# Decode attention over the paged cache: loading pages two keys to a partition, with the matching later-key sums and value products

A Trainium2 kernel in raw Bass, reviewed for correctness before it was run.

## The reference

~~~python
import jax, jax.numpy as jnp
from jax import lax
import numpy as np
D_MODEL = 1024
BATCH = 1
SEQ = 512
DEPTH = 1
DEC_BATCH = 8
DEC_SEQ = 1
PAST_LEN = 4096
PAGE_SIZE = 128
SB_HEADS = 8
SB_HEAD_DIM = 64
SB_WIDTH = SB_HEADS * SB_HEAD_DIM
SB_BLOCK = 128
SB_BIAS_HI = -2.0
SB_BIAS_LO = -10.0
GLA_HEADS = 4
GLA_DK = 64
GLA_DV = 128
GLA_KW = GLA_HEADS * GLA_DK
GLA_VW = GLA_HEADS * GLA_DV
GLA_GATE_RANK = 16
GLA_GATE_TAU = 16.0
GLA_CHUNK = 64
PEER_HEADS = 8
PEER_N_KEYS = 128
PEER_N_EXPERTS = PEER_N_KEYS * PEER_N_KEYS
PEER_TOPK = 16
PEER_QDIM = 256
PEER_HALF = PEER_QDIM // 2
PEER_BLOCK = 256
PLE_DIM = 256
RMS_EPS = 1e-6
_IN_SIZES = (SB_WIDTH, SB_WIDTH, SB_WIDTH,
             GLA_KW, GLA_KW, GLA_VW, GLA_VW,
             GLA_GATE_RANK,
             D_MODEL, D_MODEL)
IN_COLS = sum(_IN_SIZES)
_IN_SPLITS = tuple(int(s) for s in np.cumsum(_IN_SIZES)[:-1])
kernel_name = 'hybrid_stickbreak_gla_peer_step'
def rmsnorm(x, g):
    xf = x.astype(jnp.float32)
    y = xf * lax.rsqrt(jnp.mean(xf * xf, axis=-1, keepdims=True) + RMS_EPS)
    return (y * g.astype(jnp.float32)).astype(x.dtype)
def sb_attend(q, k_segs, v_segs, q_off, k_pos, bias):
    b, tq, h, d = q.shape
    qb = min(SB_BLOCK, tq)
    nq = -(-tq // qb)
    qp = jnp.pad(q, ((0, 0), (0, nq * qb - tq), (0, 0), (0, 0)))
    q_blocks = qp.reshape(b, nq, qb, h, d).transpose(1, 0, 2, 3, 4)
    pos_blocks = (q_off + jnp.arange(nq * qb)).reshape(nq, qb)
    split_pts = [int(s) for s in np.cumsum([kk.shape[1] for kk in k_segs])[:-1]]
    scale = d ** -0.5
    bias_f = bias.astype(jnp.float32)[None, :, None, None]
    def one_block(args):
        qblk, pblk = args
        z = jnp.concatenate([jnp.einsum('bqhd,bkhd->bhqk', qblk, kk) for kk in k_segs],
                            axis=-1).astype(jnp.float32) * scale + bias_f
        mask = k_pos[None, :] < pblk[:, None]
        log_beta = jax.nn.log_sigmoid(z)
        log_keep = jnp.where(mask, jax.nn.log_sigmoid(-z), 0.0)
        later = lax.cumsum(log_keep, axis=3, reverse=True) - log_keep
        w = jnp.where(mask, jnp.exp(log_beta + later), 0.0).astype(qblk.dtype)
        ws = jnp.split(w, split_pts, axis=-1)
        return sum(jnp.einsum('bhqk,bkhd->bqhd', wi, vi) for wi, vi in zip(ws, v_segs))
    out = lax.map(one_block, (q_blocks, pos_blocks))
    return out.transpose(1, 0, 2, 3, 4).reshape(b, nq * qb, h, d)[:, :tq]
def gla_scan(q, k, v, log_a, s0):
    b, t, h, dk = q.shape
    dv = v.shape[-1]
    c = min(GLA_CHUNK, t)
    n = -(-t // c)
    pad = ((0, 0), (0, n * c - t), (0, 0), (0, 0))
    def blocks(a):
        a = jnp.pad(a.astype(jnp.float32), pad)
        return a.reshape(b, n, c, h, a.shape[-1]).transpose(1, 0, 3, 2, 4)
    causal = jnp.tril(jnp.ones((c, c), dtype=bool))
    def step(s, inp):
        qc, kc, vc, ac = inp
        cum = jnp.cumsum(ac, axis=2)
        o = jnp.einsum('bhtd,bhde->bhte', qc * jnp.exp(cum), s)
        diff = jnp.where(causal[:, :, None], cum[:, :, :, None, :] - cum[:, :, None, :, :], -jnp.inf)
        scores = jnp.einsum('bhtd,bhtsd,bhsd->bhts', qc, jnp.exp(diff), kc)
        o = o + jnp.einsum('bhts,bhse->bhte', scores, vc)
        last = cum[:, :, -1:, :]
        s = jnp.exp(last[:, :, 0, :])[..., None] * s + jnp.einsum('bhsd,bhse->bhde', kc * jnp.exp(last - cum), vc)
        return s, o
    s_fin, o = lax.scan(step, s0.astype(jnp.float32), (blocks(q), blocks(k), blocks(v), blocks(log_a)))
    o = o.transpose(1, 0, 3, 2, 4).reshape(b, n * c, h, dv)[:, :t]
    return o.astype(v.dtype), s_fin
def peer(x, w_q, sub_keys, expert_u, expert_v):
    t, d = x.shape
    blk = min(PEER_BLOCK, t)
    nb = -(-t // blk)
    xb = jnp.pad(x, ((0, nb * blk - t), (0, 0))).reshape(nb, blk, d)
    def one_block(xc):
        q = (xc @ w_q).reshape(blk, PEER_HEADS, 2, PEER_HALF)
        s = jnp.einsum('thcd,hcnd->thcn', q, sub_keys).astype(jnp.float32)
        s1, i1 = lax.top_k(s[:, :, 0], PEER_TOPK)
        s2, i2 = lax.top_k(s[:, :, 1], PEER_TOPK)
        cand = (s1[..., :, None] + s2[..., None, :]).reshape(blk, PEER_HEADS, PEER_TOPK * PEER_TOPK)
        top_s, top_c = lax.top_k(cand, PEER_TOPK)
        e = (jnp.take_along_axis(i1, top_c // PEER_TOPK, axis=-1) * PEER_N_KEYS
             + jnp.take_along_axis(i2, top_c % PEER_TOPK, axis=-1))
        g = jax.nn.softmax(top_s, axis=-1)
        act = jax.nn.gelu(jnp.einsum('td,thkd->thk', xc, expert_u[e]).astype(jnp.float32), approximate=False)
        return jnp.einsum('thk,thkd->td', (g * act).astype(xc.dtype), expert_v[e])
    y = lax.map(one_block, xb)
    return y.reshape(nb * blk, d)[:t]
def trunk_layer(h, p, q_off, past_k, past_v, s0, norm1_g, w_in, b_gate, qa_norm_g, ka_norm_g, sb_bias,
                w_alpha, b_alpha, ob_norm_g, w_up_a, w_up_b, w_o, norm2_g, w_peer_q, peer_sub_keys,
                expert_u, expert_v, norm3_g, w_ple, w_ple_gate):
    bsz, t, _ = h.shape
    xn = rmsnorm(h, norm1_g)
    z = xn @ w_in
    qa, ka, va, qb, kb, vb, rb, ab, gza, gzb = jnp.split(z, _IN_SPLITS, axis=-1)
    qa = rmsnorm(qa.reshape(bsz, t, SB_HEADS, SB_HEAD_DIM), qa_norm_g)
    ka = rmsnorm(ka.reshape(bsz, t, SB_HEADS, SB_HEAD_DIM), ka_norm_g)
    va = va.reshape(bsz, t, SB_HEADS, SB_HEAD_DIM)
    new_pos = q_off + jnp.arange(t)
    if past_k is None:
        k_segs, v_segs, k_pos = (ka,), (va,), new_pos
    else:
        k_segs, v_segs = (past_k, ka), (past_v, va)
        k_pos = jnp.concatenate([jnp.arange(past_k.shape[1]), new_pos])
    ya = sb_attend(qa, k_segs, v_segs, q_off, k_pos, sb_bias).reshape(bsz, t, SB_WIDTH)
    qb = qb.reshape(bsz, t, GLA_HEADS, GLA_DK) * (GLA_DK ** -0.5)
    kb = kb.reshape(bsz, t, GLA_HEADS, GLA_DK)
    vb = vb.reshape(bsz, t, GLA_HEADS, GLA_DV)
    log_a = (jax.nn.log_sigmoid((ab @ w_alpha + b_alpha).astype(jnp.float32)) / GLA_GATE_TAU
             ).reshape(bsz, t, GLA_HEADS, GLA_DK)
    ob, s_new = gla_scan(qb, kb, vb, log_a, s0)
    yb = rmsnorm(ob, ob_norm_g).reshape(bsz, t, GLA_VW) * jax.nn.silu(rb)
    ga = jax.nn.sigmoid(gza + b_gate[0])
    gb = jax.nn.sigmoid(gzb + b_gate[1])
    h = h + (ga * (ya @ w_up_a) + gb * (yb @ w_up_b)) @ w_o
    h = h + peer(rmsnorm(h, norm2_g).reshape(bsz * t, D_MODEL), w_peer_q, peer_sub_keys,
                 expert_u, expert_v).reshape(bsz, t, D_MODEL)
    h = h + (p @ w_ple) * jax.nn.sigmoid(rmsnorm(h, norm3_g) @ w_ple_gate)
    return h, ka, va, s_new
def setup_inputs(seed: int = 0) -> dict:
    key = jax.random.key(seed)
    ks = jax.random.split(key, 32)
    f = jnp.float32
    n_pages = PAST_LEN // PAGE_SIZE
    n_used = DEC_BATCH * n_pages
    n_pool = n_used + n_used // 4
    def nrm(k, shape, scale):
        return jax.random.normal(k, shape, f) * scale
    def gain(k, shape):
        return 1.0 + 0.02 * jax.random.normal(k, shape, f)
    page_table = jax.random.permutation(ks[7], n_pool)[:n_used].reshape(DEC_BATCH, n_pages).astype(jnp.int32)
    sb_bias = (jnp.linspace(SB_BIAS_HI, SB_BIAS_LO, SB_HEADS, dtype=f)[None, :]
               + nrm(ks[27], (DEPTH, SB_HEADS), 0.1))
    return {
        'x_prompt': nrm(ks[0], (BATCH, SEQ, D_MODEL), 1.0),
        'x_sample': nrm(ks[1], (DEC_BATCH, DEC_SEQ, D_MODEL), 1.0),
        'p_prompt': nrm(ks[2], (DEPTH, BATCH, SEQ, PLE_DIM), 1.0),
        'p_sample': nrm(ks[3], (DEPTH, DEC_BATCH, DEC_SEQ, PLE_DIM), 1.0),
        'cache_k': nrm(ks[4], (DEPTH, n_pool, PAGE_SIZE, SB_HEADS, SB_HEAD_DIM), 1.0),
        'cache_v': nrm(ks[5], (DEPTH, n_pool, PAGE_SIZE, SB_HEADS, SB_HEAD_DIM), 1.0),
        'state_gla': nrm(ks[6], (DEPTH, DEC_BATCH, GLA_HEADS, GLA_DK, GLA_DV), 0.3),
        'page_table': page_table,
        'norm1_g': gain(ks[8], (DEPTH, D_MODEL)),
        'w_in': nrm(ks[9], (DEPTH, D_MODEL, IN_COLS), D_MODEL ** -0.5),
        'b_gate': nrm(ks[10], (DEPTH, 2, D_MODEL), 0.1),
        'qa_norm_g': gain(ks[11], (DEPTH, SB_HEAD_DIM)),
        'ka_norm_g': gain(ks[12], (DEPTH, SB_HEAD_DIM)),
        'sb_bias': sb_bias,
        'w_alpha': nrm(ks[13], (DEPTH, GLA_GATE_RANK, GLA_KW), GLA_GATE_RANK ** -0.5),
        'b_alpha': nrm(ks[14], (DEPTH, GLA_KW), 0.1),
        'ob_norm_g': gain(ks[15], (DEPTH, GLA_DV)),
        'w_up_a': nrm(ks[16], (DEPTH, SB_WIDTH, D_MODEL), SB_WIDTH ** -0.5),
        'w_up_b': nrm(ks[17], (DEPTH, GLA_VW, D_MODEL), GLA_VW ** -0.5),
        'w_o': nrm(ks[18], (DEPTH, D_MODEL, D_MODEL), D_MODEL ** -0.5),
        'norm2_g': gain(ks[19], (DEPTH, D_MODEL)),
        'w_peer_q': nrm(ks[20], (DEPTH, D_MODEL, PEER_HEADS * PEER_QDIM), D_MODEL ** -0.5),
        'peer_sub_keys': nrm(ks[21], (DEPTH, PEER_HEADS, 2, PEER_N_KEYS, PEER_HALF), PEER_HALF ** -0.5),
        'expert_u': nrm(ks[22], (DEPTH, PEER_N_EXPERTS, D_MODEL), D_MODEL ** -0.5),
        'expert_v': nrm(ks[23], (DEPTH, PEER_N_EXPERTS, D_MODEL), 0.25),
        'norm3_g': gain(ks[24], (DEPTH, D_MODEL)),
        'w_ple': nrm(ks[25], (DEPTH, PLE_DIM, D_MODEL), PLE_DIM ** -0.5),
        'w_ple_gate': nrm(ks[26], (DEPTH, D_MODEL, D_MODEL), D_MODEL ** -0.5),
    }
def reference(x_prompt, x_sample, p_prompt, p_sample, cache_k, cache_v, state_gla, page_table,
              norm1_g, w_in, b_gate, qa_norm_g, ka_norm_g, sb_bias, w_alpha, b_alpha, ob_norm_g, w_up_a,
              w_up_b, w_o, norm2_g, w_peer_q, peer_sub_keys, expert_u, expert_v, norm3_g, w_ple, w_ple_gate):
    dec_b, n_pages = page_table.shape
    past_len = n_pages * PAGE_SIZE
    hp, hs = x_prompt, x_sample
    kp_l, vp_l, sp_l, ks_l, vs_l, ss_l = [], [], [], [], [], []
    for i in range(DEPTH):
        lw = (norm1_g[i], w_in[i], b_gate[i], qa_norm_g[i], ka_norm_g[i], sb_bias[i], w_alpha[i], b_alpha[i],
              ob_norm_g[i], w_up_a[i], w_up_b[i], w_o[i], norm2_g[i], w_peer_q[i], peer_sub_keys[i],
              expert_u[i], expert_v[i], norm3_g[i], w_ple[i], w_ple_gate[i])
        s0 = jnp.zeros((hp.shape[0], GLA_HEADS, GLA_DK, GLA_DV), jnp.float32)
        hp, kp, vp, sp = trunk_layer(hp, p_prompt[i], 0, None, None, s0, *lw)
        past_k = cache_k[i][page_table].reshape(dec_b, past_len, SB_HEADS, SB_HEAD_DIM)
        past_v = cache_v[i][page_table].reshape(dec_b, past_len, SB_HEADS, SB_HEAD_DIM)
        hs, ksn, vsn, ssn = trunk_layer(hs, p_sample[i], past_len, past_k, past_v, state_gla[i], *lw)
        kp_l.append(kp); vp_l.append(vp); sp_l.append(sp)
        ks_l.append(ksn); vs_l.append(vsn); ss_l.append(ssn)
    return (hp, hs, jnp.stack(kp_l), jnp.stack(vp_l), jnp.stack(sp_l),
            jnp.stack(ks_l), jnp.stack(vs_l), jnp.stack(ss_l))
_drawn_inputs = setup_inputs
def setup_inputs(seed=0):
    import zlib
    import numpy as np
    out = dict(_drawn_inputs(seed))
    spreads = {}
    factors = {'b_gate': 3.259,
     'qa_norm_g': 8.0,
     'ka_norm_g': 3.092,
     'ob_norm_g': 3.773,
     'norm2_g': 3.327,
     'norm3_g': 177.901}
    for name, (base, spread) in spreads.items():
        noise = np.random.default_rng([zlib.crc32(name.encode()), seed]).standard_normal(out[name].shape)
        drawn = base * np.exp(spread * noise) if base else spread * noise
        out[name] = __import__('jax').numpy.asarray(drawn.astype(out[name].dtype))
    for name, factor in factors.items():
        out[name] = (out[name] * factor).astype(out[name].dtype)
    return out
~~~

## The kernel before

This version passed the check below.

Parts that the change does not touch are left out, as marked.

~~~python
from contextlib import ExitStack
import numpy as np
import concourse.bass as bass
from concourse import mybir
F32 = mybir.dt.float32
U32 = mybir.dt.uint32
I32 = mybir.dt.int32
ALU = mybir.AluOpType
ACT = mybir.ActivationFunctionType
AX = mybir.AxisListType
P = 128
D = 1024
KD = D // P
SEQ = 512
NB = 8
T = SEQ + NB
HALF = T // 2
HALVES = ((0, HALF), (HALF, T))
NT = SEQ // P
ROWS = [P] * NT + [NB]
PASS_COLS = ((0, 2 * P), (2 * P, T))
PASS_TILES = ((0, 1), (2, 3, NT))
H = 8
HD = 64
GH = 4
GDK, GDV = 64, 128
CHUNK = 64
NCH = SEQ // CHUNK
RANK = 16
TAU = 16.0
PAGES = 32
PAGE_ROW = H * HD
PAGE_COLS = 32
PH = 8
NKEYS = 128
TOPK = 16
SEL = PH * TOPK
PLE = 256
EPS = 1e-6
NEG = -1e30
LOWEST = -3.0e38
HP = P // 2
QUAD = 4
K_QUADS = 3
RING_K = QUAD * K_QUADS
RING_V = 8
HALF_V = RING_V // 2
V_ROUNDS = PAGES // RING_V
V_EARLY = 5
V_FIRST = V_EARLY * PAGES
V_BANK = (7, 0, 0, 0, 2, 0, 2, 0)
V_NEXT = (False, True, True, True, True, True, False, False)
V_AFTER = {2: 2, 3: 3, 5: 4, 6: 5, 7: 6}
KEYS_BANK = (6, 1, 1, 1)
Z_BANKS = ((2, 3, 4), (5, 6, 7))
Y_BANK = 1
Z_PARTS = (((0, 0),), ((1, 0), (3, 384)), ((2, 0),))
Z_AT = {0: 0, 1: 512, 3: 896, 2: 1024}
Z_COLS = 1280
BEHIND_AT = {0: 512, 1: 768}
FOLD_AT = {1: 1, 4: 2}
PAGES_BESIDE = {0: 2, 1: 2, 3: 0, 2: 0}
HALF_HD = 32
V_IN_HEADS = (((1, 7),), ((2, 0), (2, 1), (2, 2)), ((2, 3), (2, 4)), ((2, 5), (2, 6), (2, 7)), ((3, 0), (3, 1)),
              ((3, 2), (3, 3)), ((3, 4), (3, 5)), ((3, 6), (3, 7)))
HEAD_KEYS = (4, 3, 3, 3, 3, 3, 3, 2)
SPREAD_SAMPLES, SPREAD_BANKS = 4, (6, 7, 4, 5)
FIRST_KEYS = 4
EARLY_KEYS = (3, 3, 3, 13)
GATE_KEYS = (4, 4, 4, 4, 4, 4, 2, 0)
V_IN_GATES = {4: ((4, 0), (4, 1)), 5: ((4, 2), (4, 3)), 6: ((4, 4), (4, 5)), 7: ((4, 6), (4, 7))}
V_IN_WO = {0: ((5, 0),), 1: ((5, 1), (5, 2)), 2: ((5, 3), (5, 4)), 3: ((5, 5), (5, 6)), 4: ((5, 7),),
           5: ((6, 0), (6, 1)), 6: ((6, 2), (6, 3)), 7: ((6, 4), (6, 5))}
V_IN_PQ = {0: (6, 6), 1: (7, 0), 2: (7, 2), 3: (7, 4), 4: (7, 6)}
FOLD_WO = {2: 4, 6: 5}
FOLD_PQ = {3: 6, 5: 7}
FIRST_QUERIES, FIRST_LISTS = 10, 7
QUERIES_AT = ({-1: 9, 0: 10, 1: 11, 3: 12, 4: 13, 5: 14, 6: 15},
              {g: j for j, g in enumerate((49, 50, 51, 52, 55, 56, 57, 58, 61, 62, 63, 64, 67, 68, 69, 70))})
LISTS_AT = ({0: 7, 3: 8, 4: 9, 5: 10, 6: 11, 9: 12, 10: 13, 11: 14, 12: 15},
            {g + 3: j for g, j in QUERIES_AT[1].items()})
PAIRS_AT = {(0, 1): 1, (0, 2): 7, (0, 3): 13, (1, 0): 17, (1, 1): 23, (1, 2): 29, (1, 3): 35,
            (2, 0): 56, (2, 1): 62, (2, 2): 68, (2, 3): 74, (3, 0): 78, (3, 1): 82, (3, 2): 86, (3, 3): 90}
PASS_AT = 11
EMBED_AT = (76, 89, 102)
SAMPLE_ROUND = 16
SAMPLES_AT = 92
QUARTERS_STEP, EMBEDDINGS_STEP = 24, 24
QUARTER = 256
SAMPLE_LISTS_AT = 77
PAIR_SLOTS = 32
HEAD_SLOTS = PAIR_SLOTS // 2
RING_W = 3
RING_G = 8
RING_S = 4
ROUNDS = SEL // RING_G
STEPS = 2 * ROUNDS
S_QA, S_KA, S_QB, S_KB, S_VA, S_VB, S_RB, S_GA, S_GB = 0, 4, 8, 10, 12, 16, 20, 24, 32
S_UP, S_WO, S_PQ, S_END = 40, 48, 56, 72
FRONT = (*range(S_QA, S_KA), *range(S_QB, S_VA), *range(S_VB, S_RB), *range(S_VA, S_VB), *range(S_KA, S_QB), *range(S_RB, S_GA))
FRONT_USES, PASS_USES, RB_USES = len(FRONT), 48, 4
RB_AT = 7
def rounds_of(t):
    return ROUNDS + 1 if t == NT - 1 else ROUNDS
def is_sample_round(t, i):
    return t == NT - 1 and i == SAMPLE_ROUND
def first_slot(t, i):
    return RING_G * i
def pass_use(p):
    return FRONT_USES + (PASS_USES + RB_USES) * p
def rb_use(m):
    return FRONT_USES + PASS_USES + m
def gate_use(p, m, u):
    return pass_use(p) + 3 * m + u
def up_use(p, m):
    return pass_use(p) + 3 * m + 2
def wo_use(p, i):
    return pass_use(p) + 24 + i
def pq_use(p, j):
    return pass_use(p) + 32 + j
CONSTS = {}
def _consts():
    i, j = np.arange(P)[:, None], np.arange(P)[None, :]
    pieces = [
        ("ident", i == j),
        ("mean_head", (i // HD == j // HD) / float(HD)),
        ("neg_tri", -1.0 * (i >= j)),
        ("neg_mask", NEG * (i >= j)),
        ("keep_mask", i < j),
        ("gla_mask", (i <= j) & (i // CHUNK == j // CHUNK)),
        ("page_reset", np.broadcast_to(np.arange(512) % PAGES != 0, (P, 512))),
        ("ident64", i % HP == j[:, 0:HP]),
        ("iota16", np.broadcast_to(np.arange(TOPK), (P, TOPK))),
        ("sample_of", np.arange(P)[:, None] // (P // NB) == np.arange(NB)[None, :]),
        ("own_head", i[:, 0:1] % PAGE_COLS == np.arange(H)[None, :]),
        ("mean_model", np.full((P, 1), 1.0 / D)),
        ("mean_gdv", np.full((P, 1), 1.0 / GDV)),
        ("neg_one", np.full((P, 1), -1.0)),
        ("zero", np.zeros((P, 1))),
        ("eps", np.full((P, 1), EPS)),
        ("one", np.ones((P, 1))),
        ("chunk_reset", np.broadcast_to(np.arange(SEQ) % CHUNK != 0, (P, SEQ))),
    ]
    at = 0
    for name, a in pieces:
        CONSTS[name] = (at, at + a.shape[1])
        at += a.shape[1]
    return np.concatenate([np.asarray(a, np.float32) for _, a in pieces], axis=1)
N_CONST = _consts().shape[1] - SEQ
V_G1, V_QG, V_KG, V_BA, V_BG, V_OG, N_VEC = 0, 8, 9, 10, 12, 28, 29
class Steps:
    def __init__(self, eng, own):
        self.eng, self.own, self.count, self.last = eng, own, {}, None
    def also(self, op, *args, signal=None, **kw):
        sem = signal if signal is not None else self.own
        key = sem.name
        self.count[key] = self.count.get(key, 0) + 1
        op(*args, **kw).then_inc(sem, 1)
        self.last = (sem, self.count[key])
    def settle(self):
        if self.last is not None:
# ... lines 162 to 171 left out
def build(nc, A):
    with ExitStack() as ctx:
        COLS = 53200
        arena = ctx.enter_context(nc.sbuf_tensor("arena", [P, COLS], F32))
        bank = [ctx.enter_context(nc.psum_tensor(f"bank{i}", [P, 512], F32))[:, :] for i in range(8)]
        def sem(name):
            return ctx.enter_context(nc.semaphore(name))
# ... lines 179 to 202 left out
        back4, end_back4 = lay(zone4, [
            ("xsw", 2 * D), ("expert_sw", 2 * SEL), ("gate_sw", 2 * SEL), ("diag", RING_G * HP), ("gring", RING_G * 2 * D)])
        assert back4["diag"][1] <= zone4 + NB * PAGE_ROW
        assert end_back4 <= end4 <= COLS, (end_back4, end4)
        tail, end_tail = lay(kept["wring"][0], [("ple_w", 2 * D), ("xn3T", D)])
        assert end_tail <= kept["wring"][1]
        maps = {}
        for m in (kept, first, later, front2, back2, front3, front4, back4, tail):
            maps.update(m)
        def view(name):
            a, b = maps[name]
            return arena[:, a:b]
        def cst(name):
            a, b = CONSTS[name]
            return arena[:, maps["consts"][0] + a:maps["consts"][0] + b]
        vecs = view("vecs")
        ident = cst("ident")
        wring = view("wring").rearrange("p (s c) -> p s c", s=RING_W)
        qk = view("qk").rearrange("p (m t) -> p m t", m=8)
# ... lines 222 to 235 left out
        tmp = arena[:, tmp_at:end1]
        assert tmp_at >= maps["kt"][0]
        xn = view("xn").rearrange("p (m t) -> p m t", m=8)
        srb = view("srb").rearrange("p (m t) -> p m t", m=4)
        chunk_reset = arena[:, zone3:zone3 + SEQ]
        kdr = view("kdr").rearrange("p (t m c) -> p t m c", t=NT, m=2)
        kd = view("ob")[:, 0:2 * SEQ].rearrange("p (m t) -> p m t", m=2)
        ob = view("ob").rearrange("p (m t) -> p m t", m=4)
        yaT = arena[:, zone3:zone3 + 4 * T].rearrange("p (m t) -> p m t", m=4)
        xT = view("xT").rearrange("p (m t) -> p m t", m=8)
        qbc = view("xT")[:, 0:NB * PAGE_ROW].rearrange("p (b c) -> p b c", b=NB)
        zs = view("zs")
        part_l, part_sum = view("part")[:, 0:512], view("part")[:, 512:1024]
        kring = view("kring").rearrange("p (s c) -> p s c", s=RING_K)
        vring = view("vring").rearrange("p (s c) -> p s c", s=RING_V)
        qa_sq = view("vring")[:, 0:2 * T].rearrange("p (u t) -> p u t", u=2)
        qa_std = view("vring")[:, 2 * T:6 * T].rearrange("p (u t) -> p u t", u=4)
        la = view("la").rearrange("p (m t) -> p m t", m=2)
        abT = view("abT")
        v_own = [view("abT")[:, 0:512], view("la")[:, 0:512]]
        page_table = view("pt").bitcast(I32)
        abw = view("abw").rearrange("p (k c) -> p k c", k=KD)
        q_rows, q_gain, q_dump = (view("part")[:, P * n:P * n + P] for n in range(3))
        q_root = view("part")[:, 3 * P:3 * P + 2]
        last_q_weights = view("zs")[:, 1024:2048]
        head_part = lambda u: slice(HD * u, HD * u + HD)
        alw = view("alw")
        v_cols = view("v_cols").rearrange("p (m b) -> p m b", m=4)
# ... lines 264 to 335 left out
        scratch_s = nc.dram_tensor("scratch_scores", (NB, 16 * NKEYS), F32, kind="Internal").ap()
        scratch_v = nc.dram_tensor("scratch_best", (NB, 16 * TOPK), F32, kind="Internal").ap()
        scratch_i = nc.dram_tensor("scratch_places", (NB, 16 * TOPK), U32, kind="Internal").ap()
        scratch_e = nc.dram_tensor("scratch_expert", (NB, SEL), U32, kind="Internal").ap()
        scratch_g = nc.dram_tensor("scratch_gate", (NB, SEL), F32, kind="Internal").ap()
        scratch_x = nc.dram_tensor("scratch_x", (NB, D), F32, kind="Internal").ap()
# ... lines 342 to 351 left out
        AB_ITEM = len(items)
# ... lines 353 to 355 left out
        ALPHA_ITEM = len(items)
        items += [("alpha", m, half) for m in range(2) for half in range(2)]
        VB_ITEM = len(items)
# ... lines 359 to 361 left out
        LATE_ITEM = len(items)
# ... lines 363 to 367 left out
        N_ITEMS = len(items)
# ... lines 369 to 431 left out
            if m < 32:
                half, q = divmod(m - 24, 4)
                return (kstep, 6 + 6 * p + 3 * half + q + 1) if q < 3 else (wo_ready, (2 * (half + 1), 4 + 3 * (half + 1))[p])
            return pq_ready, 16 * p + m - 32 + 1
        def gates_before(p):
            return (16 + RB_USES) * p
        def page_numbers(engine, first, count):
            return nc.values_load_multi_w_load_instructions(
                page_table[0:1, first:first + count], engines=[engine], min_val=0, max_val=A["cache_k"].shape[0] - 1,
                skip_runtime_bounds_check_because="the entries of the page table are pages of the cache")[1]
        def item_bank(i):
            return bank[i % 6] if i < LATE_ITEM else bank[4 + i % 2]
        def value_slot(n):
            if n < V_FIRST:
                return vring[:, n % RING_V], v_early[n % RING_V], 16 * (n // RING_V + 1)
            i, s = divmod(n - V_FIRST, RING_K + RING_V)
            slot = kring[:, s] if s < RING_K else vring[:, s - RING_K]
            return slot, v_wide[s // HALF_V], 16 * HALF_V * (i + 1)
        block = ctx.enter_context(nc.Block())
        @block.sync
        def _(sp):
            def stream(a, b):
                for n in range(a, b):
                    if n >= RING_W:
                        sp.wait_ge(*slot_free(n - RING_W))
                    sp.dma_start(wring[:, n % RING_W], A["w_stream"][stream_tile(n)]).then_inc(w_in_slot[n % RING_W], 16)
            for k in range(4):
                sp.dma_start(xT[:, 2 * k:2 * k + 2], A["xT"][:, 2 * k:2 * k + 2]).then_inc(x_landed[k], 16)
                if k == 0:
                    sp.dma_start(vecs[:, 0:N_VEC], A["vecs"]).then_inc(vecs_landed, 16)
# ... lines 462 to 469 left out
            sp.dma_start(bias_row, A["sb_bias"].partition_broadcast(P)).then_inc(wab_landed, 16)
            sp.wait_ge(qb_ready, 2)
            stream(3, 8)
            sp.dma_start(chunk_reset, A["consts"][:, N_CONST:N_CONST + SEQ]).then_inc(reset_landed, 16)
            stream(8, 16)
            sp.wait_ge(table_landed, 16)
            read_numbers = {}
            def early_pages(first, end):
                for n in range(first, end):
                    if n % RING_V == 0:
                        read_numbers[n // RING_V] = page_numbers(mybir.EngineType.SP, n, RING_V)
                    page, s = read_numbers[n // RING_V][n % RING_V], n % RING_V
                    sp.wait_ge(v_free, n + 1)
                    sp.dma_start(vring[:, s, :], A["cache_v"][bass.ds(page, 1)].rearrange("a p n -> (a p) n")).then_inc(v_early[s], 16)
            early_pages(0, RING_V)
            stream(16, 21)
            sp.wait_ge(proj_taken, LATE_ITEM)
            sp.wait_ge(vs_taken, 2)
            sp.dma_start(A["new_v"][0:SEQ].rearrange("(t p) c -> p t c", p=P), vab[:, 0:NT, 0:512]).then_inc(out_done, 16)
            sp.dma_start(A["new_v"][SEQ:T], vab[0:NB, NT, 0:512]).then_inc(out_done, 16)
            sp.wait_ge(sc_ready, 4)
            sp.dma_start(sstate, A["state"]).then_inc(state_landed, 16)
            stream(21, 22)
            early_pages(RING_V, RING_V + HALF_V)
            stream(22, 23)
            early_pages(RING_V + HALF_V, 2 * RING_V)
            stream(23, FRONT_USES)
            sp.wait_ge(states_done, 2)
# ... lines 498 to 510 left out
            sp.dma_start(h1A, A["x_rows"][0:2 * P].rearrange("(t p) c -> p t c", p=P)).then_inc(rows_landed, 16)
            early_pages(6 * RING_V, 4 * PAGES + RING_V)
            for m in range(8):
                stream(gate_use(0, m, 0) + RING_W, gate_use(0, m, 0) + 2 * RING_W)
# ... lines 515 to 519 left out
                elif 4 <= m < 7:
                    early_pages(4 * PAGES + (m - 3) * RING_V, 4 * PAGES + (m - 2) * RING_V)
            stream(wo_use(0, 3), pq_use(0, 3))
            def other_rows(t):
# ... lines 524 to 533 left out
            def other_first_lists():
                slots = slice(0, HEAD_SLOTS)
                sp.wait_ge(first_ready, 1)
                for to, of in both_halves:
                    sp.dma_start(expert_sw[to, 0, slots], expert[of, 0, slots]).then_inc(first_lists, 16)
                    sp.dma_start(gate_sw[to, 0, slots], gate[of, 0, slots]).then_inc(first_lists, 16)
            sp.wait_ge(k_sum, K_QUADS + NB * PAGES // QUAD)
            sp.wait_ge(xn2_ready, 2)
            other_rows(0)
# ... lines 543 to 607 left out
            def put_rows(t):
                sp.wait_ge(y_out, t + 1)
                R = ROWS[t]
# ... lines 611 to 623 left out
            for c2 in range(2):
                cols = slice(512 * c2, 512 * c2 + 512)
                sp.wait_ge(y_out, (NT - 1) + c2 + 1)
                sp.dma_start(A["y"][(NT - 1) * P:NT * P, cols], h1row(NT - 1)[:, cols]).then_inc(out_done, 16)
            sp.wait_ge(y_out, NT + 2)
            for q in range(4):
                sp.dma_start(A["y"][SEQ:T, chunk(q)], h1_quarters[group(q)]).then_inc(out_done, 16)
            sp.wait_ge(out_done, 16 * 14)
        @block.gpsimd
        def _(pool):
            c = Steps(pool, pool_steps)
            pool.memset(mean_column, 1.0 / D).then_inc(front_set, 1)
            pool.memset(eps_column, EPS).then_inc(front_set, 1)
            pool.memset(view("abw"), 0.0).then_inc(front_set, 1)
            pool.memset(alw, 0.0).then_inc(front_set, 1)
            pool.memset(xs_pad, 0.0).then_inc(front_set, 1)
            pool.dma_start(page_table[0:1, :], A["page_table"]).then_inc(table_landed, 16)
            pool.wait_ge(table_landed, 16)
            def load_page(slot, cache, landed, page):
                pool.dma_start(slot, cache[bass.ds(page, 1)].rearrange("a p n -> (a p) n")).then_inc(landed, 16)
            for n in range(NB * PAGES // QUAD):
                if n % 2 == 0:
                    pages = page_numbers(mybir.EngineType.Pool, n * QUAD, 2 * QUAD)
                i = n % K_QUADS
                pool.wait_ge(k_sum, n + 1)
                for u in range(QUAD):
                    load_page(kring[:, QUAD * i + u], A["cache_k"], k_landed[i], pages[QUAD * (n % 2) + QUAD - 1 - u])
            following = page_numbers(mybir.EngineType.Pool, V_FIRST, RING_V)
            for i in range(V_FIRST // RING_V, NB * PAGES // RING_V):
                pages = following
                if i + 1 < NB * PAGES // RING_V:
                    following = page_numbers(mybir.EngineType.Pool, (i + 1) * RING_V, RING_V)
                for s in range(RING_V):
                    n = i * RING_V + s
                    slot, landed, _ = value_slot(n)
                    if n < V_FIRST + RING_K:
                        pool.wait_ge(k_sum, K_QUADS + NB * PAGES // QUAD)
                    elif n < V_FIRST + RING_K + RING_V:
                        pool.wait_ge(v_free, RING_V + n - RING_K - RING_V + 1)
                    else:
                        pool.wait_ge(v_wide_free, n - V_FIRST - RING_K - RING_V + 1)
                    load_page(slot, A["cache_v"], landed, pages[s])
            pool.wait_ge(v_done, NB)
            pool.wait_ge(y_taken, 5)
            for t in range(NT):
                for i in range(rounds_of(t)):
                    for s in ((0, 2, 4, 6, 1, 3, 5, 7) if t == i == 0 else range(RING_G)):
                        samples = is_sample_round(t, i)
                        pair, slot = divmod(first_slot(t, i) + s, PAIR_SLOTS)
                        if samples and s == 0:
                            pool.wait_ge(sample_in, 16 * (NB + 2))
                        elif t == pair == 0 and slot < HEAD_SLOTS:
                            if slot == 0:
                                pool.wait_ge(first_ready, 1)
                            elif slot == 1:
                                pool.wait_ge(first_lists, 64)
                        elif t == pair == 0 and slot == HEAD_SLOTS:
                            pool.wait_ge(sel_ready, 1)
                        elif t == pair == 0 and slot == HEAD_SLOTS + 1:
                            pool.wait_ge(lists_landed[0], 64)
                        elif not samples and slot == 0:
                            pool.wait_ge(sel_ready, 4 * t + pair + 1)
                        elif not samples and slot == 1:
                            pool.wait_ge(lists_landed[t % 2], 64 * (4 * (t // 2) + pair + 1))
                        if s % 2 == 0:
                            pool.wait_ge(g_used, t * 64 + i * 4 + s // 2 + 1)
                        if samples:
                            rows = sidx[:, s:s + 1]
                        else:
                            rows = (expert_sw[:, t % 2] if s % 2 else expert[:, t])[:, first_slot(t, i) + s:first_slot(t, i) + s + 1]
                        pool.indirect_dma_start(gring[:, s, :], None, A["experts"],
                                                bass.IndirectOffsetOnAxis(ap=rows, axis=0)).then_inc(g_landed[s], 16)
        @block.scalar
        def _(act):
            c = Steps(act, act_steps)
            A_ = nc.scalar.activation
# ... lines 700 to 702 left out
            act.wait_ge(front_set, 2)
            logs_and_exps = lambda: act.preload_act_table_set("natural_log_exp_and_others")
            def inverse_root(out, mean, signal):
                c.also(A_, out, mean, ACT.Ln, bias=eps_column)
# ... lines 707 to 1023 left out
            def h2_root(t):
                R = ROWS[t]
# ... lines 1026 to 1030 left out
            def x3_half(t, c2):
                R = ROWS[t]
# ... lines 1033 to 1039 left out
            def ple_sigmoid_half(t, c2):
                R = ROWS[t]
# ... lines 1042 to 1140 left out
        def _(dve):
            c = Steps(dve, dve_steps)
            V = nc.vector
# ... lines 1144 to 1171 left out
            def multiply_keys(n):
                i, b = n % K_QUADS, n // (PAGES // QUAD)
                if n % (SPREAD_SAMPLES * PAGES // QUAD) == 0:
                    dve.wait_ge(qb_taken, 1 + 4 * (b // SPREAD_SAMPLES + 1))
                dve.wait_ge(k_landed[i], 16 * QUAD * (n // K_QUADS + 1))
                four = kring[:, QUAD * i:QUAD * i + QUAD]
                V.tensor_tensor(four, four, qbc[:, b:b + 1, :].to_broadcast([P, QUAD, PAGE_ROW]), ALU.mult).then_inc(k_mul, 1)
            def sum_heads(n):
                i, b, first = n % K_QUADS, n // (PAGES // QUAD), PAGES - QUAD - QUAD * (n % (PAGES // QUAD))
                dve.wait_ge(k_mul, n + 1)
                V.tensor_reduce(z4[:, b:b + 1, first:first + QUAD, :].rearrange("p a c h -> p (a c) h"),
                                kring[:, QUAD * i:QUAD * i + QUAD].rearrange("p u (h d) -> p u h d", d=HD), AX.X, ALU.add).then_inc(k_sum, 1)
            def keys(steps):
                for step in range(key_steps[0], key_steps[0] + steps):
# ... lines 1186 to 1191 left out
                return zs[:, 512 * q:512 * q + 512]
            def scores_bias(q):
                dve.wait_ge(k_sum, K_QUADS + 2 * PAGES // QUAD * (q + 1))
                if q >= 1:
                    dve.wait_ge(dec_z, q)
                zb3 = two_samples(q).rearrange("p (b h g) -> p b h g", b=2, h=H)
                brow = bias_row.rearrange("p (b h g) -> p b h g", b=1, g=1).to_broadcast([P, 2, H, PAGES])
                c.also(V.tensor_tensor, zb3, zb3, brow, ALU.add)
                c.then(absolute, part_l, two_samples(q), signal=zb_ready)
            def scores_softplus(q):
                dve.wait_ge(dec_l, q + 1)
                c.also(V.scalar_tensor_tensor, out=part_l, in0=two_samples(q), scalar=0.0, in1=part_l, op0=ALU.max, op1=ALU.add)
                c.then(V.tensor_tensor_scan, part_sum, cst("page_reset"), part_l, 0.0, ALU.mult, ALU.add, signal=dec_sp)
            def scores_argument(q):
                dve.wait_ge(dec_z, q + 1)
                c.also(V.tensor_tensor, two_samples(q), two_samples(q), bank[KEYS_BANK[q]][:, :], ALU.add, signal=dec_arg)
            def own_heads(b):
                if b < V_EARLY:
                    dve.wait_ge(v_free, RING_V + (b + 1) * PAGES)
                else:
                    dve.wait_ge(v_wide_free, (b - V_EARLY + 1) * PAGES)
                if b >= 2:
                    dve.wait_ge(v_done, b - 1)
                own = cst("own_head").rearrange("p (h o) -> p h o", o=1).to_broadcast([P, H, HD])
                by_head = lambda x: x.rearrange("p (h d) -> p h d", d=HD)
                c.also(V.tensor_tensor, by_head(v_own[b % 2]), by_head(bank[V_BANK[b]][:, :]), own, ALU.mult, signal=v_masked)
            keys(FIRST_KEYS)
            for j in range(4):
                head_norm(j)
                if j == 3:
                    c.settle()
                    dve.sem_inc(v_free, RING_V)
                keys(EARLY_KEYS[j])
            dve.wait_ge(wab_landed, 96)
# ... lines 1226 to 1233 left out
            for m in range(2):
                c.also(V.tensor_tensor_scan, cum[:, m], chunk_reset, la[:, m, 0:SEQ], 0.0, ALU.mult, ALU.add)
            c.settle()
            chunks = lambda x: x.rearrange("p m (c i) -> p (m c) i", i=CHUNK)
            ch = chunks(cum)
            c.also(V.tensor_tensor, chunks(kt), ch, ch[:, :, CHUNK // 2 - 1:CHUNK // 2].to_broadcast([P, 2 * NCH, CHUNK]), ALU.subtract)
            c.also(V.tensor_tensor, chunks(kd), ch[:, :, CHUNK - 1:CHUNK].to_broadcast([P, 2 * NCH, CHUNK]), ch, ALU.subtract, signal=la_in)
            keys(4)
            dve.wait_ge(gla_e, 6)
# ... lines 1243 to 1248 left out
            keys(12)
            mask4 = cst("gla_mask").rearrange("p (a c) -> p a c", a=1).to_broadcast([P, 4, P])
            def gla_masks(u):
                for par in range(2):
# ... lines 1253 to 1342 left out
            def add_rows(p, half):
                dve.wait_ge(rows_landed, 16 if p == 0 else 48)
                for n, t in enumerate(PASS_TILES[p]):
                    R = ROWS[t]
# ... lines 1347 to 1349 left out
            def second_norm(p):
                dve.wait_ge(second_landed, 32)
                for t in PASS_TILES[p]:
                    R = ROWS[t]
# ... lines 1354 to 1375 left out
            FIRST_HALF, LAST_HALF, ALL = slice(0, PH // 2), slice(PH // 2, PH), slice(0, PH)
            def select_lists(t, heads):
                R = ROWS[t]
# ... lines 1379 to 1385 left out
            def select_best(t, heads):
                R = ROWS[t]
                each = range(heads.start, heads.stop)
                two_best([cand[0:R, h % 4] for h in each], [top[0:R, 0, h] for h in each], [top_u[0:R, 2, h] for h in each])
            def select_places(t, heads, done):
                R = ROWS[t]
# ... lines 1392 to 1401 left out
            def select_keys(t, part, heads):
                R = ROWS[t]
# ... lines 1404 to 1491 left out
            def third_norm(t):
                R = ROWS[t]
# ... lines 1494 to 1497 left out
            def embed(t):
                R = ROWS[t]
# ... lines 1500 to 1608 left out
        def _(pe):
# ... lines 1610 to 1644 left out
            def head_means(j):
# ... lines 1646 to 1651 left out
                for half, (a, b) in enumerate(HALVES):
                    mm(bank[6 + half][:, 0:HALF], cst("mean_head"), sq[:, a:b], start=True, stop=True).then_inc(qkmean, 1)
            def key_mean(j, half):
                a, b = HALVES[half]
                pe.wait_ge(qksq, 2 * (j + 1))
                pe.wait_ge(qkstd, 2 * j + half)
                mm(bank[6][:, 0:HALF], cst("mean_head"), ob_tmp[:, (j - 4) % 3, a:b], start=True, stop=True).then_inc(qkmean, 1)
            def sample_queries():
                pe.wait_ge(qb_ready, 1)
# ... lines 1661 to 1701 left out
            for a, b in HALVES:
                out = item(made_items[0])[:, 0:HALF]
                made_items[0] += 1
                for k in range(KD):
                    rows = slice(32 * (k % 4), 32 * (k % 4) + 32)
                    last = mm(out[rows], abw[:, k], xn[:, k, a:b], start=(k < 4), stop=(k >= 4), skip_group_check=True)
                last.then_inc(proj_ready, 1)
            for j in range(2, 4):
# ... lines 1710 to 1715 left out
            def fold_samples(n):
                i = VB_ITEM + 5 * n + 4
                pe.wait_ge(proj_taken, i + 1)
                if n == 0:
                    pe.wait_ge(qb_taken, 1)
                    pe.wait_ge(qkstd, 8)
                mm(bank[6 + n][0:NB, :], cst("own_head"), vs_sums[n], start=True, stop=True).then_inc(vs_ready, 1)
            pe.wait_ge(xn_ready, KD + 1)
            for s0 in (S_VB, S_VA):
                for q in range(4):
# ... lines 1726 to 1733 left out
                    if q % 2 == 1:
                        out = item(made_items[0] + NT) if q == 1 else bank[(made_items[0] + NT) % 6]
                        for k in range(2 * q - 2, 2 * q + 2):
                            rows = slice(32 * (k % 4), 32 * (k % 4) + 32)
                            wk = weights(FRONT.index(s0 + k // 2)).rearrange("p (k c) -> p k c", k=2)[:, k % 2]
                            last = mm(out[rows], xs_pad[:, k], wk, start=(k < 4), stop=(k >= 4), skip_group_check=True)
                            if k in (2 * q - 1, 3):
                                last.then_inc(kstep, 1)
                            elif k == KD - 1:
                                last.then_inc(proj_ready, 1)
                    if s0 == S_VA and q == 0:
                        fold_samples(0)
                made_items[0] += 5
            def later_keys(q):
                pe.wait_ge(dec_sp, q + 1)
                late = lambda x: x.rearrange("p (r g) -> p r g", g=PAGES)
                out = bank[KEYS_BANK[q]][:, :]
                mm(out, cst("neg_tri"), part_l, start=True, stop=True)
                mm(late(out)[:, :, 1:PAGES], wide("neg_one"), late(part_sum)[:, :, 0:PAGES - 1],
                   start=False, stop=True, skip_group_check=True).then_inc(dec_z, 1)
            w4 = zs.rearrange("p (b h g) -> p b g h", b=NB, h=H)
            zrow = cst("zero").to_broadcast([P, 512])
            def v_page(b, n, group):
                slot, landed, count = value_slot(b * PAGES + n)
                pe.wait_ge(landed, count)
                at = PAGE_COLS * group
                mm(bank[V_BANK[b]][at:at + H, :], w4[:, b, PAGES - 1 - n], slot, start=False, stop=True,
                   skip_group_check=True).then_inc(v_free if b < V_EARLY else v_wide_free, 1)
            def v_half(b, half):
                if half == 0:
                    pe.wait_ge(dec_w, b // 2 + 1)
                    if b in V_AFTER:
                        pe.wait_ge(v_taken, V_AFTER[b])
                    else:
                        mm(bank[V_BANK[b]][:, :], wide("zero"), zrow, start=True, stop=True)
                for s in range(HALF_V):
                    v_page(b, half * HALF_V + s, s)
            def v_halves(b, first, end):
                for half in range(first, end):
                    v_half(b, half)
            def v_fold(b):
                pe.wait_ge(v_masked, b + 1)
                for m in range(4):
                    last = mm(bank[V_BANK[b]][:, m:m + 1], v_own[b % 2][:, m * P:m * P + P], cst("one"), start=True, stop=True)
                last.then_inc(v_done, 1)
            pe.wait_ge(proj_taken, LATE_ITEM)
            pe.wait_ge(gla_in, 1)
            for m in range(2):
                for t in range(NT):
                    last = tr(bank[m][:, t * P:t * P + P], kd[:, m, t * P:t * P + P], ident)
                last.then_inc(kd_tr, 1)
            fold_samples(1)
            pe.wait_ge(gla_in, 3)
            qrow = lambda par: slice(64 * par, 64 * par + 64)
            def gla_scores(u):
                if u == 1:
                    pe.wait_ge(o_taken, 2)
                for tt in range(2):
                    for m in range(2):
                        t = slice((2 * u + tt) * P, (2 * u + tt) * P + P)
                        for par in range(2):
                            last = mm(bank[2 + par][:, (2 * tt + m) * P:(2 * tt + m) * P + P], kt[qrow(par), m, t], qt[qrow(par), m, t],
                                      start=True, stop=True)
                            if tt == 1 and m == 1:
                                last.then_inc(sc_ready, 1)
            def gla_updates(u):
# ... lines 1800 to 1813 left out
            def gla_rows(u):
                pe.wait_ge(sc_done, 2 * u + 2)
                pe.wait_ge(states_done, u + 1)
                for tt in range(2):
                    for m in range(2):
# ... lines 1819 to 1823 left out
                        for c2 in range(2):
                            for par in range(2):
# ... lines 1826 to 1828 left out
                                if tt == 1 and m == 1 and c2 == 1:
                                    last.then_inc(o_ready, 1)
            def late(n):
                if n < 8:
                    project_half(S_KA + n // 2, n % 2)
                else:
                    project_half(S_RB + n - 8, 0, PASS_COLS[0])
            def sample_values(b):
# ... lines 1837 to 1839 left out
                elif b >= 2:
                    pe.wait_ge(vb_taken, b - 1)
                mm(bank[b % 2][:, :], ident[0:NB, b:b + 1].to_broadcast([NB, P]), vab[0:NB, NT, 512:1024], start=True, stop=True).then_inc(vb_ready, 1)
            gla_scores(0)
            late(0)
# ... lines 1845 to 1889 left out
            for h in range(GH):
# ... lines 1891 to 1893 left out
                for half, (a, b) in enumerate(HALVES):
                    mm(bank[4 + half][:, 0:HALF], wide("mean_gdv"), ob_tmp[:, h % 3, a:b], start=True, stop=True).then_inc(ob_mean, 1)
                v_half(1, h)
            pe.wait_ge(qk_done, 8)
# ... lines 1898 to 1900 left out
            def head_scores(h):
                m, rows = h // 2, qrow(h % 2)
                for j, parts in enumerate(Z_PARTS):
# ... lines 1904 to 1907 left out
                    mask = cst("neg_mask").rearrange("p (a c) -> p a c", a=1).to_broadcast([P, len(parts), P])
                    mm(blocks, ident, mask, start=False, stop=True, skip_group_check=True).then_inc(z_ready, 1)
            def head_sums(h):
                at = 2 * Z_COLS * (h % 2) + Z_COLS
# ... lines 1912 to 2022 left out
            def x2_transposes(t):
                R = ROWS[t]
# ... lines 2025 to 2089 left out
            def x3_transposes(t):
                R = ROWS[t]
# ... lines 2092 to 2101 left out
            def ple_piece(t, c2, part):
                R = ROWS[t]
                _, columns, _, banks = end_buffers(t)
                pe.wait_ge(x3t_taken, 2 * t + part + 1)
                for k in range(4 * part, 4 * part + 4):
                    last = mm(bank[banks[c2]][0:R, :], columns[:, k, 0:R], wpg(k)[:, 512 * c2:512 * c2 + 512], start=(k == 0), stop=(k == KD - 1))
# ... lines 2108 to 2112 left out
            def ple_embedding(t):
                R = ROWS[t]
                banks = embedding_banks(t)
                for c2 in range(2):
                    for k in range(2):
                        last = mm(bank[banks[c2]][0:R, :], pT[:, k, t * P:t * P + R], ple_w[:, k, 512 * c2:512 * c2 + 512], start=(k == 0), stop=(k == 1))
                    last.then_inc(ple_ready, 1)
            def expert_values(g, start=False):
                for c2 in range(2):
                    cols = slice(D + 512 * c2, D + 512 * c2 + 512)
# ... lines 2123 to 2210 left out
def kernel(x_prompt, x_sample, p_prompt, p_sample, cache_k, cache_v, state_gla, page_table, norm1_g, w_in, b_gate,
# ... lines 2212 to 2232 left out
    vecs = np.concatenate([
        col(n(norm1_g)[0]), np.tile(n(qa_norm_g)[0], 2)[:, None], np.tile(n(ka_norm_g)[0], 2)[:, None],
# ... lines 2235 to 2261 left out
    for name, a in feeds.items():
        arrays[name + "_in"] = np.ascontiguousarray(a)
        aps[name] = nc.dram_tensor(name + "_in", a.shape, mybir.dt.from_np(a.dtype), kind="ExternalInput").ap()
    for name, shape in outs.items():
        aps[name] = nc.dram_tensor(name + "_out", shape, F32, kind="ExternalOutput").ap()
# ... lines 2267 to 2276 left out
~~~

## The change

Each cache page is fetched as 64 partitions holding two consecutive keys each, so every descriptor moves 4 KiB instead of 2 KiB. Two pages then fill the two halves of a pair of ring slots. Slot parity becomes the key's place within its partition, so the softplus values are first added in pairs and scanned over 16 page pairs per row. The later-key sums come from three matmuls: a triangular one on the pair sums, an identity one that gives the odd key back its even neighbour, and one with minus ones for the later page pairs.

~~~diff
--- before.py
+++ after.py
@@ -117,8 +117,10 @@
 def wo_use(p, i):
     return pass_use(p) + 24 + i
 def pq_use(p, j):
     return pass_use(p) + 32 + j
+PAIR_COLS = 2 * H * PAGES // 2
+PAIR_ROWS = (slice(0, HP), slice(HP, P))
 CONSTS = {}
 def _consts():
     i, j = np.arange(P)[:, None], np.arange(P)[None, :]
     pieces = [
@@ -127,9 +129,9 @@
         ("neg_tri", -1.0 * (i >= j)),
         ("neg_mask", NEG * (i >= j)),
         ("keep_mask", i < j),
         ("gla_mask", (i <= j) & (i // CHUNK == j // CHUNK)),
-        ("page_reset", np.broadcast_to(np.arange(512) % PAGES != 0, (P, 512))),
+        ("page_reset", np.broadcast_to(np.arange(PAIR_COLS) % (PAGES // 2) != 0, (P, PAIR_COLS))),
         ("ident64", i % HP == j[:, 0:HP]),
         ("iota16", np.broadcast_to(np.arange(TOPK), (P, TOPK))),
         ("sample_of", np.arange(P)[:, None] // (P // NB) == np.arange(NB)[None, :]),
         ("own_head", i[:, 0:1] % PAGE_COLS == np.arange(H)[None, :]),
@@ -244,9 +246,9 @@
         yaT = arena[:, zone3:zone3 + 4 * T].rearrange("p (m t) -> p m t", m=4)
         xT = view("xT").rearrange("p (m t) -> p m t", m=8)
         qbc = view("xT")[:, 0:NB * PAGE_ROW].rearrange("p (b c) -> p b c", b=NB)
         zs = view("zs")
-        part_l, part_sum = view("part")[:, 0:512], view("part")[:, 512:1024]
+        part_l, part_sum, part_pair = view("part")[:, 0:512], view("part")[:, 512:512 + PAIR_COLS], view("part")[:, 512 + PAIR_COLS:1024]
         kring = view("kring").rearrange("p (s c) -> p s c", s=RING_K)
         vring = view("vring").rearrange("p (s c) -> p s c", s=RING_V)
         qa_sq = view("vring")[:, 0:2 * T].rearrange("p (u t) -> p u t", u=2)
         qa_std = view("vring")[:, 2 * T:6 * T].rearrange("p (u t) -> p u t", u=4)
@@ -440,14 +442,16 @@
                 page_table[0:1, first:first + count], engines=[engine], min_val=0, max_val=A["cache_k"].shape[0] - 1,
                 skip_runtime_bounds_check_because="the entries of the page table are pages of the cache")[1]
         def item_bank(i):
             return bank[i % 6] if i < LATE_ITEM else bank[4 + i % 2]
+        def two_keys(cache, page):
+            return cache[bass.ds(page, 1)].rearrange("a (q u) n -> (a q) u n", u=2)
         def value_slot(n):
             if n < V_FIRST:
-                return vring[:, n % RING_V], v_early[n % RING_V], 16 * (n // RING_V + 1)
+                return vring, n % RING_V, v_early[n % RING_V], 16 * (n // RING_V + 1)
             i, s = divmod(n - V_FIRST, RING_K + RING_V)
-            slot = kring[:, s] if s < RING_K else vring[:, s - RING_K]
-            return slot, v_wide[s // HALF_V], 16 * HALF_V * (i + 1)
+            ring, slot = (kring, s) if s < RING_K else (vring, s - RING_K)
+            return ring, slot, v_wide[s // HALF_V], 16 * HALF_V * (i + 1)
         block = ctx.enter_context(nc.Block())
         @block.sync
         def _(sp):
             def stream(a, b):
@@ -478,10 +482,10 @@
                 for n in range(first, end):
                     if n % RING_V == 0:
                         read_numbers[n // RING_V] = page_numbers(mybir.EngineType.SP, n, RING_V)
                     page, s = read_numbers[n // RING_V][n % RING_V], n % RING_V
-                    sp.wait_ge(v_free, n + 1)
-                    sp.dma_start(vring[:, s, :], A["cache_v"][bass.ds(page, 1)].rearrange("a p n -> (a p) n")).then_inc(v_early[s], 16)
+                    sp.wait_ge(v_free, (n | 1) + 1)
+                    sp.dma_start(vring[PAIR_ROWS[s % 2], s - s % 2:s - s % 2 + 2], two_keys(A["cache_v"], page)).then_inc(v_early[s], 16)
             early_pages(0, RING_V)
             stream(16, 21)
             sp.wait_ge(proj_taken, LATE_ITEM)
             sp.wait_ge(vs_taken, 2)
@@ -638,32 +642,32 @@
             pool.memset(alw, 0.0).then_inc(front_set, 1)
             pool.memset(xs_pad, 0.0).then_inc(front_set, 1)
             pool.dma_start(page_table[0:1, :], A["page_table"]).then_inc(table_landed, 16)
             pool.wait_ge(table_landed, 16)
-            def load_page(slot, cache, landed, page):
-                pool.dma_start(slot, cache[bass.ds(page, 1)].rearrange("a p n -> (a p) n")).then_inc(landed, 16)
+            def load_page(ring, first, half, cache, landed, page):
+                pool.dma_start(ring[PAIR_ROWS[half], first:first + 2], two_keys(cache, page)).then_inc(landed, 16)
             for n in range(NB * PAGES // QUAD):
                 if n % 2 == 0:
                     pages = page_numbers(mybir.EngineType.Pool, n * QUAD, 2 * QUAD)
                 i = n % K_QUADS
                 pool.wait_ge(k_sum, n + 1)
                 for u in range(QUAD):
-                    load_page(kring[:, QUAD * i + u], A["cache_k"], k_landed[i], pages[QUAD * (n % 2) + QUAD - 1 - u])
+                    load_page(kring, QUAD * i + QUAD - 2 - (u - u % 2), u % 2, A["cache_k"], k_landed[i], pages[QUAD * (n % 2) + u])
             following = page_numbers(mybir.EngineType.Pool, V_FIRST, RING_V)
             for i in range(V_FIRST // RING_V, NB * PAGES // RING_V):
                 pages = following
                 if i + 1 < NB * PAGES // RING_V:
                     following = page_numbers(mybir.EngineType.Pool, (i + 1) * RING_V, RING_V)
                 for s in range(RING_V):
                     n = i * RING_V + s
-                    slot, landed, _ = value_slot(n)
+                    ring, slot, landed, _ = value_slot(n)
                     if n < V_FIRST + RING_K:
                         pool.wait_ge(k_sum, K_QUADS + NB * PAGES // QUAD)
                     elif n < V_FIRST + RING_K + RING_V:
-                        pool.wait_ge(v_free, RING_V + n - RING_K - RING_V + 1)
+                        pool.wait_ge(v_free, RING_V + (n | 1) - RING_K - RING_V + 1)
                     else:
-                        pool.wait_ge(v_wide_free, n - V_FIRST - RING_K - RING_V + 1)
-                    load_page(slot, A["cache_v"], landed, pages[s])
+                        pool.wait_ge(v_wide_free, (n | 1) - V_FIRST - RING_K - RING_V + 1)
+                    load_page(ring, slot - slot % 2, slot % 2, A["cache_v"], landed, pages[s])
             pool.wait_ge(v_done, NB)
             pool.wait_ge(y_taken, 5)
             for t in range(NT):
                 for i in range(rounds_of(t)):
@@ -1200,9 +1204,11 @@
                 c.then(absolute, part_l, two_samples(q), signal=zb_ready)
             def scores_softplus(q):
                 dve.wait_ge(dec_l, q + 1)
                 c.also(V.scalar_tensor_tensor, out=part_l, in0=two_samples(q), scalar=0.0, in1=part_l, op0=ALU.max, op1=ALU.add)
-                c.then(V.tensor_tensor_scan, part_sum, cst("page_reset"), part_l, 0.0, ALU.mult, ALU.add, signal=dec_sp)
+                of_key = part_l.rearrange("p (g u) -> p u g", u=2)
+                c.then(V.tensor_tensor, part_pair, of_key[:, 0], of_key[:, 1], ALU.add)
+                c.then(V.tensor_tensor_scan, part_sum, cst("page_reset"), part_pair, 0.0, ALU.mult, ALU.add, signal=dec_sp)
             def scores_argument(q):
                 dve.wait_ge(dec_z, q + 1)
                 c.also(V.tensor_tensor, two_samples(q), two_samples(q), bank[KEYS_BANK[q]][:, :], ALU.add, signal=dec_arg)
             def own_heads(b):
@@ -1745,20 +1751,26 @@
                         fold_samples(0)
                 made_items[0] += 5
             def later_keys(q):
                 pe.wait_ge(dec_sp, q + 1)
-                late = lambda x: x.rearrange("p (r g) -> p r g", g=PAGES)
-                out = bank[KEYS_BANK[q]][:, :]
-                mm(out, cst("neg_tri"), part_l, start=True, stop=True)
-                mm(late(out)[:, :, 1:PAGES], wide("neg_one"), late(part_sum)[:, :, 0:PAGES - 1],
+                out = bank[KEYS_BANK[q]]
+                of_key = lambda x: x.rearrange("p (g u) -> p g u", u=2)
+                mm(of_key(out), cst("neg_tri"), part_pair.rearrange("p (g o) -> p g o", o=1).to_broadcast([P, PAIR_COLS, 2]),
+                   start=True, stop=True)
+                mm(of_key(out)[:, :, 1], ident, of_key(part_l)[:, :, 0], start=False, stop=True, skip_group_check=True)
+                by_row = lambda x: x.rearrange("p (r g u) -> p r g u", r=2 * H, g=PAGES // 2)
+                before = part_sum.rearrange("p (r g o) -> p r g o", g=PAGES // 2, o=1).to_broadcast([P, 2 * H, PAGES // 2, 2])
+                mm(by_row(out)[:, :, 1:PAGES // 2], wide("neg_one"), before[:, :, 0:PAGES // 2 - 1],
                    start=False, stop=True, skip_group_check=True).then_inc(dec_z, 1)
             w4 = zs.rearrange("p (b h g) -> p b g h", b=NB, h=H)
             zrow = cst("zero").to_broadcast([P, 512])
             def v_page(b, n, group):
-                slot, landed, count = value_slot(b * PAGES + n)
+                ring, slot, landed, count = value_slot(b * PAGES + n)
                 pe.wait_ge(landed, count)
+                if b < V_EARLY and n % 2 == 0:
+                    pe.wait_ge(v_early[slot + 1], count)
                 at = PAGE_COLS * group
-                mm(bank[V_BANK[b]][at:at + H, :], w4[:, b, PAGES - 1 - n], slot, start=False, stop=True,
+                mm(bank[V_BANK[b]][at:at + H, :], w4[:, b, PAGES - 2 - (n - n % 2) + n % 2], ring[:, slot], start=False, stop=True,
                    skip_group_check=True).then_inc(v_free if b < V_EARLY else v_wide_free, 1)
             def v_half(b, half):
                 if half == 0:
                     pe.wait_ge(dec_w, b // 2 + 1)
~~~

## The check

The check is the build for the chip, then a run in the instruction-level simulator with its race detector on. The run must end, and the outputs must be finite and agree with the reference within bounds. The ways it can end:

A. it passes
B. a data race: two accesses to the same memory (SBUF, PSUM or DRAM) that nothing orders, a PSUM bank conflict among them
C. a semaphore race: a wait that different increments can meet, or an increment or clear that is not ordered with a wait and can change what the wait sees
D. deadlock or hang: instructions wait on each other for ever, whether the build finds the cycle, the simulator stops, or the run times out
E. NaN or inf turns up in an output or on the way
F. wrong values: finite, but they differ from the reference by more than the check allows
G. a read of memory that was never written or still holds another tile's data, or an access out of bounds
H. the build refuses the kernel: no space, an operand or instruction that the hardware rules do not allow, or a check of the builder such as low-precision accumulation
I. the chip stops the program with an error

## The review, before the run

**Key and value layout.**
- For K, `u` = 0, 1 go to slots `QUAD*i+2..3`, halves 0 and 1. `u` = 2, 3 go to slots `QUAD*i+0..1`.
- `sum_heads` stores slot order from `PAGES - QUAD - QUAD*(n%8)`, so the pair starting at even page m sits at g = 30-m and 31-m. Partition p holds keys 2p and 2p+1 of the 256.
- For V, `v_page` takes weight `PAGES - 2 - (n - n%2) + n%2`: page 0 gives 30, page 1 gives 31, page 31 gives 1.
- Slot parity equals page parity because 8, 160, 20 and 12 are all even. Even pages use rows 0–63 in both caches. The layouts agree.

**Later-key sums.**
- For u=0 the wanted value is minus the sum over partitions i>=p of both keys, which `neg_tri` on `part_pair` gives.
- For u=1 that sum holds L(p,0) once too often; `mm(of_key(out)[:, :, 1], ident, of_key(part_l)[:, :, 0]` adds it back with the right sign.
- `part_sum` at pair g-1 covers every later page pair. `page_reset` now resets every 16 of 256 columns, matching 16 rows of 16 pairs.
- Cancelling a softplus of about 30 costs a few 1e-6, which is harmless in the exponent.

**PSUM.** The first matmul writes all 512 columns with `start=True`; the two accumulating ones touch subsets of the same bank. This fits the written-bit rule of the Trainium skill's PSUM page. The last matmul carries `dec_z`, and PE completes matmuls in order.

**part_pair and part_sum.**
- They split the old 512 columns into 256 and 256.
- Both new DVE steps use `c.then`, so each waits for the one before. `dec_sp` sits on the scan, still once per q.
- Overwriting for q+1 comes after `scores_bias` waits `dec_z`, so all three matmul reads are finished.

**Value reads against loads.**
- A matmul now reads bytes from two DMAs. For early pages the even page waits on its own semaphore and on `v_early[slot + 1]` with the same count (n//8 agrees within a pair). The odd page follows on the same engine.
- Wide pages wait for a whole group of four (64 per round), and a pair never straddles a group.

**Reuse of slots.**
- `sp.wait_ge(v_free, (n | 1) + 1)` with 8 initial credits means pages up to (n|1)-8 were consumed, so both slots are free.
- At the handover, n=172 asks for 162, so 154 pages are consumed, including 152 and 153. n=179 asks for 168, exactly 8+160.
- n=180 asks `v_wide_free` for 2, which covers pages 160 and 161.
- The K ring still recycles by whole quads under `k_sum`, with 64 landings per quad.

**Deadlock.** The stricter wait on an even page needs only page n-7, which PE consumes before it needs n. All visible `early_pages` bounds are even, so no weight stream separates the two pages of a pair. The odd-page waits are numerically unchanged.

**DMA shapes.** Both sides are [64, 2, 512]. `(a q)` merges because a has count 1. The partition comes from dim 0 alone, as the skill's DMA page requires. The two DMAs of a pair write disjoint partitions.

**Operands.** The last matmul's moving pattern has three free dims (16, 15, 2 with step 0), the deepest in this section. It should fit; `scores_bias` already uses three free dims on DVE, and `zrow` already streams a zero step through PE. The 512 columns stay within one bank.

**Constants.** The table shrinks by 256 columns and `N_CONST` follows, so later zones shift down and keep fitting.

**Least trusted.** The four-dimensional access pattern in `later_keys`, then any use of `part_sum` or `page_reset` in the omitted lines that still assumes 512 columns.

Chances: A 86%, B 3%, C 1%, D 2%, E 1%, F 3%, G 1%, H 3%, I 0%.

Forecast: A.

## The result

The version passed the check. It also gave the right result on a Trainium2 chip.

## Which parts matter

Each of these was run through the same check:

- the change without its part at lines 1749 to 1760 (from `late = lambda x: x.rearrange("p (r g) -> p r g", g=PAGES)`) of the kernel before: was refused by the build ("AssertionError: matmul output free dimension mismatch: expected 248 (rhs free dimension), but got 496 /   line 2273, in kernel: build(nc, aps) /   line 1614, in build: @block.tensor")

## Why

**Where each key lies.** `two_keys` gives partition q the keys 2q and 2q+1 of its page, in two neighbouring ring slots. Two pages fill rows 0–63 and 64–127 of the same slot pair.
- For K, quad positions 0 and 1 go to slots `QUAD * i + 2` and `+ 3`. Positions 2 and 3 go to `QUAD * i` and `+ 1`.
- `sum_heads` stores slots in order from `PAGES - QUAD - QUAD * (n % (PAGES // QUAD))`, so pages 0 and 1 become g = 30 and 31, with g = 30 for the even keys.
- `v_page` picks `PAGES - 2 - (n - n % 2) + n % 2`, which is 30 for the even slot and 31 for the odd one.

Keeping the old weight index `PAGES - 1 - n` would swap the two keys' weights and give finite wrong values (not run).

**The later-key sum.** `neg_tri` on `part_pair` subtracts both keys of every partition i >= p. That is right for the even key.
- The odd key must not lose its even neighbour, so `mm(of_key(out)[:, :, 1], ident, of_key(part_l)[:, :, 0]` adds it back.
- The last matmul subtracts `part_sum` of the pair before. The scan resets every 16 columns, so 256 columns make 16 rows of 16 pairs.

Leaving out the identity matmul would still build on its shapes, and the odd keys would be wrong (not run).

**What the ablation shows.** The part put back holds the old `later_keys` and most of the old `v_page`. In that `later_keys`, `late(part_sum)` has 256 / 32 = 8 rows of 31 columns, or 248. The output has 16 × 31 = 496. The build refuses exactly that: "expected 248 (rhs free dimension), but got 496". So the narrower `part_sum` and the rewritten matmuls belong together. The run stops at the shape and tests no number.

**The scratch columns.** `part_sum` and `part_pair` take 256 columns each, inside the old 512. `scores_bias(q)` for q >= 1 waits `dve.wait_ge(dec_z, q)`. `dec_z` is on the third matmul, so the scores of the next q rewrite `part_l`, `part_pair` and `part_sum` only after all three have read them.

**One matmul now reads two DMAs.**
- Early pages have one semaphore per slot, so an even page adds `pe.wait_ge(v_early[slot + 1], count)`. Both pages have the same n // 8, hence the same count. The odd page runs later on the same engine.
- Wide pages wait for 64 per group of four slots, and a pair never crosses a group.

Without the added wait, rows 64–127 could be read before they land (not run).

**One DMA now writes two slots.** The even page's load must wait until the odd slot is free too, hence `(n | 1)`.
- Early: page n even waits for n + 2. After 8 credits, pages 0 to n − 7 have been consumed, which covers both slots' old pages, n − 8 and n − 7.
- Handover: n = 172 waits for 162, so 154 pages are consumed, 152 and 153 among them. n = 179 waits for 168, which is all that `v_free` reaches by 8 + 160.
- Wide: n = 180 waits for 2, so pages 160 and 161 are consumed.

With plain n, the even page could overwrite the upper slot while its old page was still unread (not run).

**No cycle among the pages.** Every printed `early_pages` bound is even, so in those calls no weight load stands between the two pages of a pair. PE consumes page n − 7 before it needs page n.

**What is not settled.** No run removes the extra wait, the `(n | 1)`, the identity matmul or the new weight index one at a time. The body of `Steps.then` and the zone layout are left out above. Nothing shown measures speed.

## On a chip

The version also gave the right result on a Trainium2 chip, so the simulator's pass is borne out for that run. The number of chip runs and the timing are not shown, so that the orderings hold under every DMA timing rests on the waits in the code counted above.

## The review in hindsight

The forecast was right. What decided it was treating the change as two new couplings and counting each: a matmul that reads two DMAs, and a DMA that fills two slots. The review closed the first with `v_early[slot + 1]` and the group of four, and the second with 162, 168 and 2 at the handover. It also worked out the sign and the need of the identity matmul, which no run tests alone.

One step was softer than the rest: "It should fit" for the pattern of (16, 15, 2) in `later_keys`. The support offered was a DVE operand and a zero step on PE, and neither settles the depth on PE. The SBUF page of the Trainium skill describes an operand as a start address with step and count pairs in a 4-D layout, and three free dims are within that. The build accepted it.

The other named doubt, omitted lines that might still take `part_sum` as 512 columns wide, was fair. The ablation shows that one such reader, the old second matmul of `later_keys`, meets a shape assertion.

## What to carry to other kernels

When a load is reshaped so that one DMA fills parts of two slots, recount both directions: the consumer must wait for every DMA that feeds its slot, and the loader must wait until every slot it touches is free. Work the counts out at the handover between rings, where a wait can sit exactly at the last increment. When a scratch buffer is halved, follow every reader of it: the build caught a matmul whose two sides no longer matched, but a reader whose shapes still agree would not meet that assertion.
